# Two-layer transformer trunk: dilated and gated attention, gated feed-forward, RMS norms

A Trainium2 kernel in Tile, and a series of changes to it. Each change is traced through the code, then its result is given.

The kernel runs two layers over 512 tokens of width 1024, with `h` resident in SBUF and the large weights split into a high and a low part that `mm3` multiplies in three products. The first layer has three attention groups: group 0 looks at the own and the previous 128-row block, while groups 1 and 2 work on rows reordered by position modulo 4, one block per residue. `wide_proj` runs a projection in four weight steps and calls the functions of its `between` lists after each, so scores, softmax and transposes are interleaved with the matmuls. The second layer pipelines scores, normalisation, transposes and value products over units (j, i). Tile pools with shared tags (`t2` with 8 slots, `psp` with 8 banks) recycle memory, the kernel runs under `tc.manual_schedule()`, tiles of one tag are first written in the written order, and Tile derives the waits.

## The inputs

The reference program's inputs, by name, type and shape:

~~~text
x: float32 [1, 512, 1024]
norm_gains: float32 [2, 4, 1024]
w_qkv_a: float32 [1, 1024, 2304]
w_o_a: float32 [1, 768, 1024]
w_q_b: float32 [1, 1024, 1024]
w_o_b: float32 [1, 1024, 1024]
kv_norm: float32 [1024]
w_kvf: float32 [1024, 2064]
b_f: float32 [16]
w_up: float32 [2, 1024, 5632]
conv_w: float32 [2, 3, 5632]
conv_b: float32 [2, 5632]
w_down: float32 [2, 2816, 1024]
~~~

## The kernel

This version passes the check below. Parts that the changes do not touch are left out, as marked.

~~~python
from contextlib import ExitStack
from itertools import chain
import concourse.bass as bass
import concourse.tile as tile
from concourse import mybir
from concourse.masks import make_identity
from concourse._compat import with_exitstack
F32 = mybir.dt.float32
F32R = mybir.dt.float32r
BF16 = mybir.dt.bfloat16
AF = mybir.ActivationFunctionType
ALU = mybir.AluOpType
D = 1024
T = 512
NB = 4
KD = D // 128
HD = 64
DFF = 2816
NF = DFF // 128
EPS = 1e-6
NEG = -1e30
BIG = 3.0e38
PAIRS = tuple(range(2, 20, 2))
ND = NF // 2
LAST = 3
# ... lines 26 to 53 left out
    def minus(self):
        raw, pair = self.half_done[-1]
        self.nc.scalar.activation(pair[:, 1], raw, AF.Copy, scale=-1.0)
# ... lines 57 to 80 left out
    def high_added(self):
        self.high(True)
        self.low_added()
    def split(self, n):
        while self.n_split < min(n, len(self.pieces)):
            self.high()
            self.low()
    def get(self):
        self.n_get += 1
        self.split(self.n_get + self.ahead - 1)
        return self.ready.pop(self.n_get - 1)
@with_exitstack
def trunk_kernel(ctx, tc, x, norm_gains, w_qkv_a, w_o_a, w_q_b, w_o_b, kv_norm, w_kvf, b_f,
# ... lines 94 to 96 left out
    cst = ctx.enter_context(tc.tile_pool(name="cst", bufs=1))
    p8 = ctx.enter_context(tc.tile_pool(name="p8", bufs=16))
    p4 = ctx.enter_context(tc.tile_pool(name="p4", bufs=10))
    p2 = ctx.enter_context(tc.tile_pool(name="p2", bufs=8))
    sml = ctx.enter_context(tc.tile_pool(name="sml", bufs=6))
    psp = ctx.enter_context(tc.tile_pool(name="psp", bufs=8, space=bass.MemoryType.PSUM))
    def t8(shape, dt=F32, name="t8"):
        return p8.tile(shape, dt, tag="t8", name=name)
    def t4(shape, dt=F32, name="t4"):
        return p4.tile(shape, dt, tag="t4", name=name)
    def t2(shape, dt=F32, name="t2"):
        return p2.tile(shape, dt, tag="t2", name=name)
    def bank(shape, name="bank"):
        return psp.tile(shape, F32, tag="ps", name=name)
    def small(n, name):
        return sml.tile([128, n], F32, tag=name, name=name)
    xv, outv = x[0], out[0]
    def cols(w, k0, nk, c0, nc_):
        return w[k0 * 128:(k0 + nk) * 128, c0:c0 + nc_].rearrange("(k p) c -> p k c", p=128)
    wqkv = w_qkv_a[0]
    pieces = []
    def add(f):
        pieces.append(f)
# ... lines 120 to 132 left out
    def add_rows(w, chunks):
        for kc in chunks:
            add(lambda raw, kc=kc: [(raw, w[kc * 128:(kc + 1) * 128, :])])
    def add_cols(w, c):
        add(lambda raw, c=c: [(raw.rearrange("p (k c) -> p k c", k=8), cols(w, 0, 8, c, 128))])
    def add_block(w, q, c):
        add(lambda raw, q=q, c=c: [(raw.rearrange("p (k c) -> p k c", k=4), cols(w, 4 * q, 4, c, 256))])
# ... lines 140 to 176 left out
    W = Weights(nc, new_raw, lambda: t8([128, 2, 1024], F32R, name="w"), pieces)
    ctx.enter_context(tc.manual_schedule())
    h = cst.tile([128, NB, D], F32, name="h")
    def load_x(b):
        sp.dma_start(h[:, b, :], xv[b * 128:(b + 1) * 128, :])
    def load_gain(src, name):
        t = t4([128, D], name=name)
        sp.dma_start(t, bass.AP(tensor=src.tensor, offset=src.offset, ap=[[0, 128], [1, D]]))
        return t
    eps_t = cst.tile([128, 1], F32, name="eps_t")
    dve.memset(eps_t, EPS)
    g_row = sml.tile([8, 128], F32, tag="grow", name="g_row", bufs=1)
# ... lines 189 to 192 left out
    def warm_up(n):
        for i in range(n):
            pe.matmul(warm, zero[:, 0:128], zero, start=True, stop=True)
# ... lines 196 to 204 left out
    act.activation(sml.tile([128, 1], F32, tag="sd", name="warm"), eps_t, AF.Sqrt)
    ident = cst.tile([128, 128], F32, name="ident")
# ... lines 207 to 210 left out
    gcol0 = sml.tile([128, 8], F32, tag="gcol0", name="gcol0", bufs=1)
    dve.tensor_copy(gcol0, pg0)
    warm_up(5)
    def columns(*ks):
        return [gcol0[:, k:k + 1] for k in ks]
# ... lines 216 to 220 left out
    mask0 = cst.tile([128, 256], F32, name="mask0")
    mask2 = cst.tile([128, 128], F32, name="mask2")
# ... lines 223 to 227 left out
    same = cst.tile([128, 4], F32, name="same")
    def mm3(o, ah, al, bh, bl, first, last, shared=False):
        pe.matmul(o, ah, bh, start=first, stop=False, skip_group_check=shared)
        pe.matmul(o, ah, bl, start=False, stop=False, skip_group_check=shared)
        pe.matmul(o, al, bh, start=False, stop=last, skip_group_check=shared)
# ... lines 233 to 249 left out
    def by_half(gain):
        return [gain[:, s] for s in H2]
    class Mix:
        def __init__(self, gain):
            self.gain, self.st = gain, {}
        def half(self, b, n, hf, o):
            self.part(b, n, o, H2[hf], n == 1)
        def part(self, b, n, o, s, last):
            if n == 0:
                self.st[b] = (small(2, "ss"), t4([128, D], name="mix"), small(1, "sd"), small(1, "vr"))
            ss, m, sd, v = self.st[b]
            junk = t2([128, 512], BF16, name="junk")
            act.activation(junk[:, :s.stop - s.start], o, AF.Square, scale=1.0 / 32, accum_out=ss[:, n % 2:n % 2 + 1])
            if last:
                act.activation(sd, ss[:, n % 2:n % 2 + 1], AF.Sqrt, bias=v)
            elif n == 0:
                dve.tensor_scalar(v, ss[:, 0:1], EPS, None, ALU.add)
            else:
                dve.tensor_tensor(v, v, ss[:, n % 2:n % 2 + 1], ALU.add)
            dve.tensor_tensor(m[:, s], o, self.gain[:, s], ALU.mult)
        def add(self, b, parts=(slice(0, D),), done=None):
            _, m, sd, _ = self.st.pop(b)
            r = small(1, "rs")
            dve.reciprocal(r, sd)
            for s in parts:
                dve.scalar_tensor_tensor(h[:, b, s], m[:, s], r, h[:, b, s], ALU.mult, ALU.add)
                if done is not None:
                    done(s)
    def new_xT(name):
        hi = [t8([128, 4, T], F32R, name=f"{name}h{i}") for i in range(2)]
        lo = [t8([128, 4, T], F32R, name=f"{name}l{i}") for i in range(2)]
        return hi, lo
    def transpose_in(b, xn, xT):
        pts = []
        for i in range(2):
            pt = bank([128, 4, 128], name="xt_ps")
            for k in range(4):
                pe.transpose(pt[:, k, :], xn[:, (4 * i + k) * 128:(4 * i + k + 1) * 128], ident)
            pts.append(pt)
        s = slice(b * 128, b * 128 + 128)
        for i, pt in enumerate(pts):
            hi, lo = xT[0][i], xT[1][i]
            act.copy(hi[:, :, s], pt)
            dve.tensor_tensor(lo[:, :, s], pt, hi[:, :, s].bitcast(F32), ALU.subtract)
        def plain(v):
            for t, pt in zip(v, pts):
                act.copy(t[:, :, s], pt)
        return plain
    def xs(xT, kc, s):
        return xT[0][kc // 4][:, kc % 4, s], xT[1][kc // 4][:, kc % 4, s]
# ... lines 300 to 304 left out
    ALL, LO, HI = slice(0, 512), slice(0, 256), slice(256, 512)
    class Proj:
        def __init__(self, KC, R, get_act):
            self.KC, self.R, self.get_act = KC, R, get_act
            self.w, self.banks, self.done = {}, {}, set()
        def weight(self, kc):
            while len(self.w) <= kc:
                self.w[len(self.w)] = W.get()
            return self.w[kc]
        def step(self, kc, b, hf):
            ah, al = self.get_act(kc)
            w = self.weight(kc)
            s = slice(b * 128, b * 128 + 128)
            if kc == 0:
                self.banks[b, hf] = bank([128, 512], name="acc")
            mm3(self.banks[b, hf], ah[:, s], al[:, s], w[0][:, H2[hf]], w[1][:, H2[hf]], kc == 0, kc == self.KC - 1)
        def both(self, kc, b):
            if (kc, b) not in self.done:
                self.done.add((kc, b))
                for hf in range(2):
                    self.step(kc, b, hf)
        def finish(self, bd, ahead, hook=None):
            n = self.KC - self.R
            if hook is None:
                for kc in range(n):
                    for b in range(NB):
                        self.both(kc, b)
                    self.w[kc] = None
            else:
                self.weight(n - 1)
                for b in range(NB):
                    if b == 2:
                        hook()
                    for kc in range(n):
                        self.both(kc, b)
            for b in range(NB):
                for hf in range(2):
                    for i in range(self.R):
                        if b == 0 and hf == 0:
                            W.ahead = ahead + self.R - i
                        self.step(n + i, b, hf)
                    bd.half(b, hf, hf, self.banks[b, hf])
            W.ahead = 4
    class Boundary:
        order = (0, 1, 2, 3)
        narrow = False
        def __init__(self, gain_mix, gain_next, name):
            self.mix, self.gain_next, self.name = Mix(gain_mix), gain_next, name
            self.xn, self.r = {}, {}
            self.xT = None
        def half(self, i, n, hf, o):
            b = self.order[i]
            self.mix.half(b, n, hf, o)
            if n == 0:
                if i >= 2:
                    self.transpose(self.order[i - 2])
                if i >= 1:
                    self.norm(self.order[i - 1])
            else:
                self.mix.add(b)
        def norm(self, b):
            self.r[b] = rstd_h(b)
            self.xn[b] = normed(b, self.r[b], by_half(self.gain_next))
# ... lines 368 to 371 left out
    class SharedBoundary(Boundary):
        order = (2, 3, 0, 1)
        def __init__(self, gain_mix, gains, name):
            super().__init__(gain_mix, None, name)
            self.gains = gains
        def half(self, i, n, hf, o):
            b = self.order[i]
            self.mix.half(b, n, hf, o)
            if (i, n) == (3, 0):
                self.transpose(self.order[1], lambda: self.norm(self.order[2]))
            elif n == 0 and i >= 1:
                self.norm(self.order[i - 1])
            if n == 1:
                self.mix.add(b)
            if (i, n) == (2, 1):
                self.transpose(self.order[0])
        def norm(self, b):
            self.r[b] = rstd_h(b)
            self.xn[b] = xn = t4([128, D], name="xn")
            dve.tensor_scalar(xn, h[:, b, :], self.r[b], None, ALU.mult)
        def transpose(self, b, later=None):
            if self.xT is None:
                self.xT = new_xT(self.name)
                self.nT = [t8([128, 4, T], name=f"nT{i}") for i in range(2)]
            xn, s = self.xn.pop(b), slice(b * 128, b * 128 + 128)
            pts, xfs = [], []
            for i in range(2):
                pt = bank([128, 4, 128], name="xt_ps")
                for k in range(4):
                    pe.transpose(pt[:, k, :], xn[:, (4 * i + k) * 128:(4 * i + k + 1) * 128], ident)
                xf = t2([128, 4, 128], name="xf")
                dve.tensor_tensor(xf, pt, self.gains[:, 4 * i:4 * i + 4, None].to_broadcast([128, 4, 128]), ALU.mult)
                pts.append(pt)
                xfs.append(xf)
            for i, xf in enumerate(xfs):
                hi, lo = self.xT[0][i][:, :, s], self.xT[1][i][:, :, s]
                act.copy(hi, xf)
                dve.tensor_tensor(lo, xf, hi.bitcast(F32), ALU.subtract)
            if later is not None:
                later()
            for i, pt in enumerate(pts):
                act.copy(self.nT[i][:, :, s], pt)
        def second(self, xT, kc):
            n, g = self.nT[kc // 4][:, kc % 4, :], self.gains[:, 8 + kc:9 + kc]
            hi, lo = xs(xT, kc, ALL)
            act.activation(hi, n, AF.Identity, scale=g)
            dve.scalar_tensor_tensor(lo, n, g, hi.bitcast(F32), ALU.mult, ALU.subtract)
    class Final:
        order = (2, 3, 0, 1)
        narrow = True
        def __init__(self, gain_mix):
            self.mix = Mix(gain_mix)
        def out(self, b):
            self.mix.add(b, H2, lambda s: sp.dma_start(outv[b * 128:(b + 1) * 128, s], h[:, b, s]))
        def half(self, i, n, hf, o):
            self.mix.half(self.order[i], n, hf, o)
            if n:
                self.out(self.order[i])
        def part(self, b, n, o, c0):
            self.mix.part(b, n, o, slice(c0, c0 + o.shape[-1]), n == 2)
            if n == 2:
                self.out(b)
    def first_products(bd, n, begin):
        bd.norm(3)
        outs = [bank([128, T], name="first") for _ in range(n)]
        ws = []
        for i, o in enumerate(outs):
            ws.append(W.get())
            feat_mm(ws[i], bd.xT, o, LO)
            if i == 0:
                W.ahead, W.ahead_dma = 1, 2
                plain = bd.transpose(2)
            if i == 1:
                begin()
                v = [t8([128, 4, T], name=f"xsum{i}") for i in range(2)]
                plain(v)
            if i == 2:
                for t, hi, lo in zip(v, *bd.xT):
                    dve.tensor_tensor(t[:, :, LO], hi[:, :, LO].bitcast(F32), lo[:, :, LO].bitcast(F32), ALU.add)
                bd.transpose(3)(v)
        for w, o in zip(ws, outs):
            feat_mm(w, bd.xT, o, HI)
        return outs, v
    def load_conv(l):
        rows = t2([44, 4, 128], name="cv_rows")
        for j in range(3):
            sp.dma_start(rows[:, j, :], conv_w[l, j].rearrange("(c p) -> c p", p=128))
        sp.dma_start(rows[:, 3, :], conv_b[l].rearrange("(c p) -> c p", p=128))
        return rows
    def conv_columns(rows):
        pc = bank([128, 4, 44], name="cv_ps")
        for j in range(4):
            pe.transpose(pc[:, j, :], rows[:, j, :], ident[:44, :44])
        cp = sml.tile([128, 4, 44], F32, tag="conv", name="conv", bufs=1)
        dve.tensor_copy(cp, pc)
        return cp
# ... lines 468 to 490 left out
    def in_one():
        t = t8([128, 2, 1024], name="dsums")
        return t[:, 0], t[:, 1]
    def in_two():
        return [t4([128, 1024], name="dsums") for _ in range(2)]
    def ffn(l, bd, cp, nxt, gain, ahead):
# ... lines 497 to 504 left out
        class Chunk:
            def __init__(self, c, banks, room=None):
                self.c, self.banks, self.room = c, banks, room
# ... lines 508 to 515 left out
            def gelu(self):
                act.activation(self.bb[:, 0, :], self.bb[:, 0, :], AF.Gelu_apprx_tanh)
            def product(self):
                c = self.c
                if c - 1 in hc:
                    pool.dma_start(hD[c - 1], hc.pop(c - 1))
                hc[c] = t2([128, T], name="hc")
                dve.tensor_tensor(hc[c], self.bb[:, 0, :], self.bb[:, 1, :], ALU.mult)
                del self.bb
        xT = None
        XA, XB = [], []
# ... lines 527 to 540 left out
        def X(i):
            return xT[0][i], xT[1][i]
        class Pair:
            def __init__(self, c):
                self.c, self.t, self.f = c, {}, {}
            def take(self, *keys):
                self.f.update(zip(keys, W.take(len(keys))))
            def add(self, key, a, b, op, out=None):
                f = self.f
                f[key] = out if out is not None else t4([128, 1024], name="wsum")
                dve.tensor_tensor(f[key], f[a], f[b], op)
            def s1(self):
                self.add("S1", "A21", "A22", ALU.add)
            def s3(self):
                self.add("S3", "A11", "A21", ALU.subtract, self.f["A21"])
            def s2(self):
                self.add("S2", "S1", "A11", ALU.subtract, self.f["A11"])
            def s4(self, out=None):
                self.add("S4", "A12", "S2", ALU.subtract, out)
# ... lines 560 to 565 left out
            def low(self, key):
                w = self.t[key]
                dve.tensor_tensor(w[:, 1], self.f[key], w[:, 0].bitcast(F32), ALU.subtract)
# ... lines 569 to 572 left out
            def new_banks(self):
                return [bank([128, T], name="up") for _ in range(2)]
            def at(self, banks, s):
                return [o[:, s] for o in banks]
            def keep(self, banks, s):
                t = t2([128, 2, 256], name="csum")
                for i, o in enumerate(banks):
                    act.copy(t[:, i], o[:, s])
                return t
            def p_1(self):
                self.G = self.new_banks()
                self.prod("A11", self.at(self.G, HI), X(0), LO, True)
            def keep_1(self):
                self.k1 = self.keep(self.G, HI)
            def p_7(self):
                self.V = self.new_banks()
                self.prod("S3", self.at(self.V, LO), XA, HI, True)
            def keep_7(self):
                self.k7 = self.keep(self.V, LO)
            def p_6(self):
                self.prod("S2", self.at(self.G, HI), XB, HI)
            def keep_2(self):
                self.k2 = self.keep(self.G, HI)
            def p_4(self):
                self.prod("A22", self.at(self.V, LO), XB, LO)
            def p_5(self):
                self.prod("S1", self.at(self.G, HI), XA, LO)
            def p_2(self):
                self.prod("A12", self.at(self.G, LO), X(1), LO)
            def p_3(self):
                self.prod("S4", self.at(self.G, HI), X(1), HI)
# ... lines 604 to 623 left out
        H = slice(0, 512), slice(512, 1024)
# ... lines 625 to 642 left out
        def pair_lows(j):
            for w, r in zip(one[j], raws.pop(j)):
                dve.tensor_tensor(w[:, 1], r, w[:, 0].bitcast(F32), ALU.subtract)
# ... lines 646 to 669 left out
        def product_of(o, a, q, w, c, bp, first=False):
            s = slice(q * 256 + bp * 128, q * 256 + bp * 128 + 128)
            mm3(o, a[0][:, s], a[1][:, s], w[0][:, c], w[1][:, c], first, False, True)
# ... lines 673 to 679 left out
        def combine_one(bp):
# ... lines 681 to 687 left out
            dve.tensor_tensor(d, d, u3, ALU.add)
        def p_11(j, bp, part=slice(0, 512)):
            product_of(db[bp, 0][:, part], two[j][0], 1, two[j][1], part, bp)
        def p_21(j, bp):
            product_of(db[bp + 2, 0], two[j][0], 2, two[j][2], H[0], bp)
        def p_12(j, bp):
            product_of(db[bp, 1], two[j][0], 0, two[j][1], H[1], bp)
        def p_1(j, bp):
            p_11(j, bp)
            p_12(j, bp)
        def run(steps):
            for _ in steps:
                pass
# ... lines 701 to 768 left out
        def half_mm(o, w, x, s, start):
            for k in range(4):
                mm3(o, w[:, 0, k, :], w[:, 1, k, :], x[0][:, k, s], x[1][:, k, s], start and k == 0, k == 3, True)
# ... lines 772 to 778 left out
        def begin():
            p.take("A11", "A12")
            p.high("A11", True)
# ... lines 782 to 817 left out
        for i, p in enumerate(pairs):
# ... lines 819 to 854 left out
            p.sum_3()
            if n and prev:
                n.s3()
            if prev:
                b.tap(1)
            if n:
                n.high("A22", True)
                n.p_1()
            else:
# ... lines 864 to 866 left out
            p.sum_4()
            if n and prev:
                n.high("S3")
            if prev:
                b.gelu()
            if n:
                n.high("S1", True)
            if prev:
                p.p_2()
# ... lines 876 to 889 left out
            if n2:
                n2.take("A11")
                n2.high("A11", True)
            if n:
                n.low("S3")
# ... lines 895 to 938 left out
    st0 = sml.tile([128, 4, 8], F32, tag="st0", name="st0", bufs=1)
    st = sml.tile([128, 3, 4, 8], F32, tag="st", name="st", bufs=1)
    xT = new_xT("xa")
    xP = new_xT("xp")
    rt = sml.tile([128, 2, 4], F32, tag="rt", name="rt", bufs=1)
    rd = tc.dram_tile([T], F32, name="rd")
    def rstd0(b):
        ss, sd = small(1, "s1"), small(1, "sd")
        junk = t2([128, D], BF16, name="junk")
        act.activation(junk, h[:, b, :], AF.Square, scale=1.0 / 32, accum_out=ss)
        act.activation(sd, ss, AF.Sqrt, bias=eps_t)
        dve.reciprocal(rt[:, 0, b:b + 1], sd)
    def factors_out():
        pool.dma_start(rd.rearrange("(b p) -> p b", p=128), rt[:, 0])
    def factors_in():
        pool.dma_start(rt[:, 1], rd.rearrange("(l r) -> l r", r=4))
    def factor(g, b):
        return rt[:, min(g, 1), b:b + 1]
    def by_fourth(a, spec="p k (l r) -> p k r l"):
        return a.rearrange(spec, r=4)
# ... lines 959 to 965 left out
    def ax(g, b, kc):
        return xs(xP if g else xT, kc, slice(b * 128, b * 128 + 128))
    qks, qkT, PT, V = {}, {}, {}, {}
    def qk_post(g, b, o):
        if b == 0:
            qks[g] = t8([128, 4, 8, HD], name=f"qk{g}")
        qk = qks[g][:, b]
        act.activation(qk.rearrange("p a d -> p (a d)"), o, AF.Identity, scale=factor(g, b))
        tu = t2([128, 2, 8, 16], name="tu")
        rb = 4 * min(g, 1) + b
        c2 = rp[:, rb, None, 0:16].to_broadcast([128, 8, 16])
        s_lo = rp[:, rb, None, 16:24].to_broadcast([128, 8, 8])
        s_hi = rp[:, rb, None, 24:32].to_broadcast([128, 8, 8])
        pool.tensor_tensor(tu[:, 0], qk[:, :, 0:16], c2, ALU.mult)
        pool.tensor_tensor(tu[:, 1, :, 0:8], qk[:, :, 8:16], s_lo, ALU.mult)
        pool.tensor_tensor(tu[:, 1, :, 8:16], qk[:, :, 0:8], s_hi, ALU.mult)
        pool.tensor_tensor(qk[:, :, 0:16], tu[:, 0], tu[:, 1], ALU.add)
    def qk_transpose(g, b):
        qk = qks[g][:, b].rearrange("p a d -> p (a d)")
        o = bank([128, 4, 128], name="qkT_ps")
        for i in range(4):
            pe.transpose(o[:, i, :], qk[:, i * 128:(i + 1) * 128], ident)
        if b == 0:
            qkT[g] = t8([128, 4, 4, 128], name=f"qkT{g}")
        dve.tensor_copy(qkT[g][:, b], o)
    P = {}
    def softmax(g, b, hd, s, mask, p):
        keep = st[:, g, b] if g else st0[:, b]
        dve.tensor_tensor_reduce(p, s, mask, -0.125, BIG, ALU.add, ALU.min, keep[:, hd:hd + 1])
        act.activation(p, p, AF.Exp, bias=keep[:, hd:hd + 1], scale=-1.0, accum_out=keep[:, 4 + hd:5 + hd])
    def scores(g, b):
        q = qkT[g]
        k0 = 0 if (g == 0 and b) else 1
        n = 256 if g == 0 else 128
        p = None
        for hh in range(2):
            hs_ = slice(64 * hh, 64 * hh + 64)
            o = bank([128, 2, n], name="s_ps")
            for pr in range(2):
                if g == 0:
                    ov = o[:, pr, k0 * 128:].rearrange("p (k c) -> p k c", c=128)
                    pe.matmul(ov, q[hs_, b, pr, :], q[hs_, b - 1 + k0:b + 1, 2 + pr, :], start=True, stop=True)
                else:
                    pe.matmul(o[:, pr, :], q[hs_, b, pr, :], q[hs_, b, 2 + pr, :], start=True, stop=True)
            if g == 0 or hh == 0:
                p = t2([128, 512 // n, n], name="p")
                P[g, b, hh] = p
            for pr in range(2):
                if g == 0:
                    softmax(g, b, 2 * pr + hh, o[:, pr, k0 * 128:], mask0[:, k0 * 128:], p[:, pr, k0 * 128:])
                else:
                    softmax(g, b, 2 * pr + hh, o[:, pr, :], mask0[:, 128:256] if g == 1 else mask2,
                            p[:, 2 * hh + pr, :])
    def p_transpose(g, b):
        if b == 0:
            PT[g] = [t8([128, 4, 4, 128], name=f"PT{g}_{i}") for i in range(2 if g == 0 else 1)]
        for pr in range(len(PT[g])):
            p = P.pop((g, b, pr))
            o = bank([128, 4, 128], name="pT_ps")
            js = [0, 1, 2, 3] if (g or b) else [1, 3]
            pf = p.rearrange("p a c -> p (a c)")
            for j in js:
                pe.transpose(o[:, j, :], pf[:, j * 128:(j + 1) * 128], ident)
            if len(js) == 4:
                act.copy(PT[g][pr][:, b], o)
            else:
                for j in js:
                    act.copy(PT[g][pr][:, b, j], o[:, j, :])
    sd = tc.dram_tile([T, 8], F32, name="sd")
    def stat_out():
        sp.dma_start(sd.rearrange("(b p) c -> p b c", p=128), st0)
    def stat_in():
        sp.dma_start(st[:, 0], sd.rearrange("(l r) c -> l r c", r=4))
    fac = {}
    def factors():
        m, l = st[:, :, :, 0:4], st[:, :, :, 4:8]
        mn = sml.tile([128, 4, 4], F32, tag="f_mn", name="f_mn", bufs=1)
        f = sml.tile([128, 3, 4, 4], F32, tag="f_f", name="f_f", bufs=1)
        w = sml.tile([128, 3, 4, 4], F32, tag="f_w", name="f_w", bufs=1)
        dve.tensor_tensor(mn, m[:, 0], m[:, 1], ALU.min)
        dve.tensor_tensor(mn, mn, m[:, 2], ALU.min)
        dve.tensor_tensor(f, mn[:, None].to_broadcast([128, 3, 4, 4]), m, ALU.subtract)
        act.activation(f, f, AF.Exp)
# ... lines 1049 to 1056 left out
    ow = {}
    def pv(g, pr):
        o = bank([128, T], name="o_ps")
        for b in range(4):
            for hh in range(2):
                hd = 2 * pr + hh
                ov = o[64 * hh:64 * hh + 64, b * 128:(b + 1) * 128]
                vs = slice(hd * 64, hd * 64 + 64)
                if g == 0:
                    ks = [0, 1] if b else [1]
                    for k in ks:
                        pe.matmul(ov, V[g][:, b - 1 + k, vs], PT[g][hh][:, b, 2 * pr + k, :],
                                  start=k == ks[0], stop=k == 1)
                else:
                    pe.matmul(ov, V[g][:, b, vs], PT[g][0][:, b, 2 * hh + pr, :], start=True, stop=True)
        ow[g, pr] = t = t2([128, T], name="ow")
        if g == 0:
            act.copy(t, o)
        else:
            act.copy(t.rearrange("p (l r) -> p r l", r=4), o.rearrange("p (r l) -> p r l", r=4))
    OT = {}
    def weigh(g, pr):
        fb = bank([128, 4, 128], name="f_ps")
        for r in range(4):
            pe.transpose(fb[:, r, :], fac[g][:, r, 2 * pr:2 * pr + 2, :].rearrange("p h d -> p (h d)"), ident)
        t = ow[g, pr].rearrange("p (l r) -> p r l", r=4)
        dve.tensor_tensor(t, t, fb, ALU.mult)
    def combine(g, pr):
        t = ow.pop((g, pr))
        if pr == 0:
            OT[g] = t8([128, 2, 2, T], F32R, name=f"OT{g}")
        act.copy(OT[g][:, 0, pr, :], t)
        dve.tensor_tensor(OT[g][:, 1, pr, :], t, OT[g][:, 0, pr, :].bitcast(F32), ALU.subtract)
    def v_proj0(between):
        banks = []
        ws = [[t.rearrange("p (k c) -> p k c", k=4) for t in W.get()] for _ in range(2)]
        for b in range(4):
            if b % 2 == 0:
                banks.append(bank([128, 2, 256], name="v_ps"))
            for kc in range(KD):
                wh, wl = ws[kc // 4]
                ah, al = ax(0, b, kc)
                mm3(banks[b // 2][:, b % 2, :], ah, al, wh[:, kc % 4, :], wl[:, kc % 4, :],
                    kc == 0, kc == KD - 1)
            if b == 1:
                V[0] = t4([128, 4, 256], name="V0")
            if b % 2:
                for i in range(2):
                    act.activation(V[0][:, b - 1 + i, :], banks[b // 2][:, i], AF.Identity, scale=factor(0, b - 1 + i))
                for f in between[b // 2]:
                    f()
    def later(f, *a):
        return lambda: f(*a)
    L = later
    W.ahead = 1
    ws, qk_banks = {}, {}
    def transposed0(b):
        pts = []
        for i in range(2):
            pt = bank([128, 4, 128], name="xt_ps")
            for k in range(4):
                pe.transpose(pt[:, k, :], h[:, b, (4 * i + k) * 128:(4 * i + k + 1) * 128], ident)
            pts.append(pt)
        return pts
    def high0(b, pts, i):
        act.copy(xT[0][i][:, :, b * 128:b * 128 + 128], pts[i])
    def low0(b, pts, i):
        s = slice(b * 128, b * 128 + 128)
        dve.tensor_tensor(xT[1][i][:, :, s], pts[i], xT[0][i][:, :, s].bitcast(F32), ALU.subtract)
    def qk0(b, *kcs):
# ... lines 1127 to 1169 left out
    dve.tensor_scalar(same, same, -NEG, NEG, ALU.mult, ALU.add)
    dve.tensor_tensor(mask2.rearrange("p (a c) -> p a c", c=4),
                      mask0[:, 128:256].rearrange("p (a c) -> p a c", c=4),
                      same[:, None, :].to_broadcast([128, 32, 4]), ALU.add)
    qk0(1, 6, 7)
# ... lines 1175 to 1186 left out
    qk_post(0, 3, qk_banks[3])
    sums = down_sums([(1, 6), (1, 7)], in_two, sp, 1, 3)
    next(sums)
    reorder((2, 3), (0,), pool.tensor_copy)
    factors_in()
    def wide_proj(g, name, post, between):
        banks = [bank([128, T], name=name) for _ in range(4)]
        for s in range(4):
            w = W.get()
            wh, wl = (t.rearrange("p (k c) -> p k c", k=2) for t in w)
            for b in range(4):
                for k in range(2):
                    kc = 2 * s + k
                    ah, al = ax(g, b, kc)
                    mm3(banks[b], ah, al, wh[:, k, :], wl[:, k, :], kc == 0, kc == KD - 1)
                if s == 3:
                    post(g, b, banks[b])
            for f in between[s]:
                f()
            next(down0, None)
    def v_post(g, b, o):
        if b == 0:
            for i in (1, 2):
                V[i] = t4([128, 4, 256], name=f"V{i}")
        act.activation(V[1][:, b, :], o[:, 0:256], AF.Identity, scale=factor(1, b))
        dve.tensor_scalar(V[2][:, b, :], o[:, 256:512], factor(2, b), None, ALU.mult)
    down0 = down_sums([*[(0, j) for j in range(ND)], (1, 8)], in_one, sp, 1, 1)
    v_proj0([[L(reorder, (2, 3), (1,), act.copy), L(qk_transpose, 0, 0), L(qk_transpose, 0, 1), L(next, down0)],
             [L(qk_transpose, 0, 2), L(qk_transpose, 0, 3), L(scores, 0, 0), L(scores, 0, 1), L(next, sums), L(next, down0)]])
    wide_proj(1, "qk_ps", qk_post, [
        [L(p_transpose, 0, 0)],
        [L(scores, 0, 2), L(scores, 0, 3), L(p_transpose, 0, 1), L(next, sums)],
        [L(p_transpose, 0, 2), L(next, sums)],
        [stat_out, L(p_transpose, 0, 3), L(next, sums)]])
    wide_proj(2, "qk_ps", qk_post, [
        [L(qk_transpose, 1, 0), L(qk_transpose, 1, 1), L(next, sums)],
        [L(qk_transpose, 1, 2), L(scores, 1, 0), L(scores, 1, 1)],
        [L(qk_transpose, 1, 3), L(p_transpose, 1, 0)],
        [L(scores, 1, 2), L(scores, 1, 3), L(p_transpose, 1, 1), stat_in]])
    W.ahead = 3
    wide_proj(1, "v_ps", v_post, [
        [L(qk_transpose, 2, 0), L(qk_transpose, 2, 1), L(p_transpose, 1, 2)],
        [L(qk_transpose, 2, 2), L(qk_transpose, 2, 3), L(scores, 2, 0), L(scores, 2, 1), L(p_transpose, 1, 3)],
        [L(scores, 2, 2), L(scores, 2, 3), L(p_transpose, 2, 0)],
        [factors, L(p_transpose, 2, 1), L(p_transpose, 2, 2), L(p_transpose, 2, 3)]])
    for g in range(2):
        for pr in range(2):
            pv(g, pr)
    weigh(0, 0)
    weigh(0, 1)
    combine(0, 0)
    pv(2, 0)
    pv(2, 1)
    weigh(1, 0)
    combine(0, 1)
    weigh(1, 1)
    combine(1, 0)
    weigh(2, 0)
    combine(1, 1)
    weigh(2, 1)
    rows = load_conv(0)
    grow = t2([16, 128], name="g_rows")
    sp.dma_start(grow[0:8, :], kv_norm.rearrange("(k p) -> k p", p=128))
    sp.dma_start(grow[8:16, :], norm_gains[1, 0].rearrange("(k p) -> k p", p=128))
    gcol = sml.tile([128, 16], F32, tag="gcol", name="gcol", bufs=1)
    cp = []
    def late():
        combine(2, 0)
        combine(2, 1)
        cp.append(conv_columns(rows))
        pg = bank([128, 16], name="g_ps")
        pe.transpose(pg, grow, ident[:16, :16])
        dve.tensor_copy(gcol, pg)
    bd = Boundary(load_gain(norm_gains[0, 1], "gain01"), load_gain(norm_gains[0, 2], "gain02"), "xb")
    Proj(6, 4, lambda kc: (OT[kc // 2][:, 0, kc % 2, :], OT[kc // 2][:, 1, kc % 2, :])).finish(bd, 4, late)
    wf = t2([128, 8, 16], name="wf")
    sp.dma_start(wf, w_kvf[:, 2048:2064].rearrange("(k p) c -> p k c", p=128))
    wfp = sml.tile([128, 8, 48], F32R, tag="wfp", name="wfp", bufs=1)
# ... lines 1265 to 1267 left out
    bfc = sml.tile([16, 1], F32, tag="bfc", name="bfc", bufs=1)
# ... lines 1269 to 1272 left out
    def halves(hh):
        own = slice(64 * hh, 64 * hh + 64)
        return own, slice(64 - 64 * hh, 128 - 64 * hh)
    def keys(c):
        o = bank([128, T], name="k_ps")
# ... lines 1278 to 1284 left out
        for hh in range(2):
            own, other = halves(hh)
            dve.tensor_tensor(ts[hh][other], o[own], ts[hh][own].bitcast(F32), ALU.subtract)
    c8 = t2([16, T], name="c8")
    def gates():
        fo = bank([48, T], name="f_ps")
        for kc in range(KD):
            for part in range(2):
                pe.matmul(fo, wfp[:, kc, :], xs(bd2.xT, kc, ALL)[part], start=kc + part == 0,
                          stop=kc + part == KD)
        z = t2([16, T], name="z")
        act.activation(z, fo[0:16], AF.Identity, bias=bfc)
        dve.tensor_tensor(z, fo[32:48], z, ALU.add)
        yield
        u = t2([16, T], name="u")
        e = t2([16, T], name="e")
        dve.tensor_scalar(u, z, -1.0, None, ALU.mult)
        dve.tensor_tensor(u, u, z, ALU.min)
# ... lines 1303 to 1306 left out
        dve.tensor_scalar(z, z, 0.0, None, ALU.min)
        lg = t2([16, T], name="lg")
        act.activation(lg, u, AF.Ln)
        dve.reciprocal(u, u)
# ... lines 1311 to 1320 left out
    def values(banks, w, s, blocks):
        for b in blocks:
            for k in range(2):
                kc = 2 * s + k
                ah, al = xs(bd2.xT, kc, slice(b * 128, b * 128 + 128))
                mm3(banks[b], ah, al, w[0][:, k, :], w[1][:, k, :], kc == 0, kc == KD - 1)
    def value_weight():
        return [t.rearrange("p (k c) -> p k c", k=2) for t in W.get()]
    def keep_values(hf, b, o):
        if hf not in Vt:
            Vt[hf] = t8([128, 4, 512], name=f"Vt{hf}")
        (act.copy if b % 2 else dve.tensor_copy)(Vt[hf][:, b, :], o)
    down1 = down_sums([(1, j) for j in range(6)], in_two, pool, 1, 0)
    first, second = bd2.order[:2], bd2.order[2:]
    gate = gates()
    banks = {b: bank([128, 512], name="v_ps") for b in bd2.order}
    wv = []
    W.ahead = 1
    for sp_, b in [(sp_, b) for b in bd2.order for sp_ in (0, 2)]:
        if len(wv) < 4:
            wv += [value_weight(), value_weight()]
# ... lines 1342 to 1353 left out
    del wv
    next(down1)
    cks = {}
    def load_ck(j):
# ... lines 1358 to 1392 left out
    for c in range(8):
# ... lines 1394 to 1399 left out
        if 1 <= c <= 5:
            next(gate)
        if c in (0, 1):
            next(down1)
        if c == 6:
            sp.dma_start(cd, c8)
    cqp = bank([128, 4, 16], name="cq_ps")
    for b in range(4):
        pe.transpose(cqp[:, b, :], c8[:, b * 128:(b + 1) * 128], ident[:16, :16])
    cq = sml.tile([128, 4, 16], F32, tag="cq", name="cq", bufs=1)
    dve.tensor_copy(cq, cqp)
    banks = [bank([128, 512], name="v_ps") for _ in range(4)]
    for s in range(4):
        values(banks, value_weight(), s, range(4))
        next(down1, None)
        if s == 0:
            W.ahead = 2
# ... lines 1417 to 1438 left out
    def f_scores(j, i):
        n = (i + 1) * 128
        nn = max(n, 256)
        if i < 2:
            o = bank([128, 2, 256], name="s_ps")
            s = [o[:, hh] for hh in range(2)]
        else:
            s = [bank([128, T], name="s_ps") for _ in range(2)]
        for hh in range(2):
            hd = 2 * j + hh
            k = kst[hd // 4][:, hd % 4, :nn]
            for m in range(2):
                pe.matmul(s[hh][:, :nn], qT[j][:, m, hh, i * 128:(i + 1) * 128], k, start=m == 0, stop=m == 1)
        return s
    def f_exp(j, i, s):
# ... lines 1454 to 1471 left out
    def f_transpose(j, i):
        p, _ = prob.pop((j, i))
        for hh in range(2):
            if i >= 2 or hh == 0:
                o = bank([128, 4, 128], name="pT_ps")
                t = t2([128, 4, 128], name="pT")
            k0 = (i + 1) * hh if i < 2 else 0
            for k in range(i + 1):
                pe.transpose(o[:, k0 + k, :], p[:, hh, k * 128:(k + 1) * 128], ident)
            if i >= 2 or hh == 1:
                act.copy(t[:, :k0 + i + 1], o[:, :k0 + i + 1])
            pT[j, i, hh] = t[:, k0:k0 + i + 1]
    ops = {}
    OTb = {}
    def f_pv(j, i):
# ... lines 1487 to 1489 left out
        for k in range(i + 1):
            for hh in range(2):
                hd = 2 * j + hh
                pe.matmul(o[64 * hh:64 * hh + 64, i * 128:(i + 1) * 128],
                          Vt[hd // 8][:, k, (hd % 8) * 64:(hd % 8) * 64 + 64], pT[j, i, hh][:, k, :],
                          start=k == 0, stop=k == i)
# ... lines 1496 to 1502 left out
    def f_out_low(j):
        o, t = ops.pop(j), OTb[j // 2]
        dve.tensor_tensor(t[:, 1, j % 2, :], o, t[:, 0, j % 2, :].bitcast(F32), ALU.subtract)
# ... lines 1506 to 1515 left out
    N = len(units)
    pv_next = 0
    down1 = down_sums([(1, 9), (1, 10)], in_one, pool, 2, 0)
    for n in range(N + 3):
        live = n < N
        if live:
            j, i = units[n]
            if i == 0 and j + 1 < 8:
                load_ck(j + 1)
            if (j, i) == (6, 0):
                W.ahead_dma = 2
                W.load(W.n_split + 3)
            s = f_scores(j, i)
        if 1 <= n <= N:
            f_norm(*units[n - 1])
        if live:
            f_exp(j, i, s)
            if n + 1 < N:
                f_bias(*units[n + 1])
            if i == 1:
                q_low(j + 1)
                if 2 <= j < 6:
                    W.minus()
                    W.low_added()
            if i == 2 and j < 2 or (j, i) >= (6, 2):
                W.low()
            if i == 3 and j:
                f_out_low(j - 1)
            q_part(j + 1 + (i > 0), (i + 3) % 4)
            if (j, i) in ((7, 1), (7, 2)):
                next(down1)
        if 2 <= n < N + 2:
            f_transpose(*units[n - 2])
        if n >= N + 3 - len(fill):
            po.both(*fill[n - N - 3 + len(fill)])
        if n % 4 == 2 or n == N:
            while pv_next < n - 2:
                ju, iu = units[pv_next]
                pv_next += 1
                f_pv(ju, iu)
                if iu == 3:
                    f_out_high(ju)
        if live and i == 0:
            q_high(j + 1)
        if live and (i == (j < 2) if j < 6 else (j, i) >= (6, 1) and W.n_split < wo + 4):
            W.high()
    for _ in range(2):
        next(down1)
    f_out_low(7)
    W.ahead, W.ahead_dma = 4, 2
    cp = conv_columns(load_conv(1))
    bd = Boundary(load_gain(norm_gains[1, 1], "gain11"), load_gain(norm_gains[1, 2], "gain12"), "xc")
    po.finish(bd, 4)
    ffn(1, bd, cp, Final(None), norm_gains[1, 3], 0)
_INS = ["x", "norm_gains", "w_qkv_a", "w_o_a", "w_q_b", "w_o_b", "kv_norm", "w_kvf", "b_f",
        "w_up", "conv_w", "conv_b", "w_down"]
_OUTS = [((1, 512, 1024), "float32")]
def _rope_table():
    import numpy as np
    inv = np.float32(500000.0) ** (-np.arange(0, 16, 2, dtype=np.float32) / np.float32(16))
    ang = np.arange(T, dtype=np.float32)[:, None] * inv.astype(np.float32)[None, :]
    c, s = np.cos(ang), np.sin(ang)
    t = np.concatenate([c, c, -s, s], axis=1).astype(np.float32)
    n = np.arange(T)
    g1 = n.reshape(128, 4).T.reshape(-1)
    return np.ascontiguousarray(t[np.concatenate([n, g1])].reshape(8, 128, 32).transpose(1, 0, 2))
def kernel(**inputs):
# ... lines 1583 to 1590 left out
    for name, a in vals:
        arrays[f"in_{name}_dram"] = a
        args.append(nc.dram_tensor(f"in_{name}_dram", a.shape, _mybir.dt.from_np(a.dtype), kind="ExternalInput").ap())
    for i, (shape, dtype) in enumerate(_OUTS):
        dt = _mybir.dt.from_np(_np.dtype(dtype))
        args.append(nc.dram_tensor(f"out_{i}_dram", shape, dt, kind="ExternalOutput").ap())
# ... lines 1597 to 1601 left out
~~~

## The check

Each version is built for the chip and then run in the instruction-level simulator with its race detector on. The run must end, and the outputs must be finite and agree with the reference within bounds. A version can fail by a data race (a PSUM bank conflict among them), a semaphore race, a deadlock, NaN or inf, wrong values, a read of memory that it has not written, or a refusal by the build. The simulator fills memory that was never written with NaN and refuses most reads of bytes that still belong to an earlier tile. Tile gives a tile its slot at its first write; tiles of one tag take their slots in the order in which the code first writes them, while other ready work may be reordered; a deadlock over slots is found when the kernel is built.

## Change 1, to the kernel above

~~~diff
--- before.py
+++ after.py
@@ -1548,7 +1548,7 @@
             f_transpose(*units[n - 2])
         if n >= N + 3 - len(fill):
             po.both(*fill[n - N - 3 + len(fill)])
-        if n % 4 == 2 or n == N:
+        if n % 4 == 2:
             while pv_next < n - 2:
                 ju, iu = units[pv_next]
                 pv_next += 1
~~~

The change drops the extra drain of pending `f_pv` calls at `n == N`, so they now run only on passes where `n % 4 == 2`. Two things are to be checked: whether a remaining pass issues `f_pv` for every unit and `f_out_high(7)` before `f_out_low(7)`, and whether the `pT` tiles now held longer leave `t2` slots for every later first write.

`j + 1 < 8` and the four 128-row blocks of `T` give 32 units, (j, i) at index 4 * j + i, so N is 32 and n runs from 0 to 34. Pass 30 drains `pv_next < 28`. Pass 34 meets 34 % 4 == 2 and drains `pv_next < 32`, that is units 28 to 31, the last of which was transposed in pass 33. Unit 31 is (7, 3), so `f_out_high(7)` follows there, and `f_out_low(7)` stands after the loop. Every unit is issued, in order.

`f_transpose` first writes one `pT` tile for i below 2 and two for i of 2 or 3. Units 28 to 31 therefore hold 1 + 1 + 2 + 2 = 6 of the eight `t2` slots. Pass 30 already holds seven before its drain: six of j = 6 and that of (7, 0).

`f_norm` in pass 32 precedes the drain's place, so it meets an unchanged two tiles. From pass 32 `live` is false, so `f_exp` and `f_bias` are not called, and `load_conv(1)` comes after pass 34's `f_pv` calls. The slots suffice.

Verdict: it passes the check.

Result: the version passed the check.

## Change 2, on top of change 1

~~~diff
--- before.py
+++ after.py
@@ -425,10 +425,12 @@
             self.mix.add(b, H2, lambda s: sp.dma_start(outv[b * 128:(b + 1) * 128, s], h[:, b, s]))
         def half(self, i, n, hf, o):
             self.mix.half(self.order[i], n, hf, o)
-            if n:
+            if n and i != NB - 2:
                 self.out(self.order[i])
         def part(self, b, n, o, c0):
             self.mix.part(b, n, o, slice(c0, c0 + o.shape[-1]), n == 2)
+            if n == 0:
+                self.out(self.order[NB - 2])
             if n == 2:
                 self.out(b)
     def first_products(bd, n, begin):
@@ -995,27 +997,31 @@
         act.activation(p, p, AF.Exp, bias=keep[:, hd:hd + 1], scale=-1.0, accum_out=keep[:, 4 + hd:5 + hd])
     def scores(g, b):
         q = qkT[g]
-        k0 = 0 if (g == 0 and b) else 1
-        n = 256 if g == 0 else 128
-        p = None
+        k0 = 0 if b else 1
         for hh in range(2):
             hs_ = slice(64 * hh, 64 * hh + 64)
-            o = bank([128, 2, n], name="s_ps")
+            o = bank([128, 2, 256], name="s_ps")
             for pr in range(2):
-                if g == 0:
-                    ov = o[:, pr, k0 * 128:].rearrange("p (k c) -> p k c", c=128)
-                    pe.matmul(ov, q[hs_, b, pr, :], q[hs_, b - 1 + k0:b + 1, 2 + pr, :], start=True, stop=True)
-                else:
-                    pe.matmul(o[:, pr, :], q[hs_, b, pr, :], q[hs_, b, 2 + pr, :], start=True, stop=True)
-            if g == 0 or hh == 0:
-                p = t2([128, 512 // n, n], name="p")
-                P[g, b, hh] = p
+                ov = o[:, pr, k0 * 128:].rearrange("p (k c) -> p k c", c=128)
+                pe.matmul(ov, q[hs_, b, pr, :], q[hs_, b - 1 + k0:b + 1, 2 + pr, :], start=True, stop=True)
+            P[g, b, hh] = p = t2([128, 2, 256], name="p")
             for pr in range(2):
-                if g == 0:
-                    softmax(g, b, 2 * pr + hh, o[:, pr, k0 * 128:], mask0[:, k0 * 128:], p[:, pr, k0 * 128:])
-                else:
-                    softmax(g, b, 2 * pr + hh, o[:, pr, :], mask0[:, 128:256] if g == 1 else mask2,
-                            p[:, 2 * hh + pr, :])
+                softmax(g, b, 2 * pr + hh, o[:, pr, k0 * 128:], mask0[:, k0 * 128:], p[:, pr, k0 * 128:])
+    def score_row(g):
+        q, banks = qkT[g], {}
+        for c in (0, 2):
+            for hh in range(2):
+                hs_ = slice(64 * hh, 64 * hh + 64)
+                banks[c, hh] = o = bank([128, 2, 2, 128], name="s_ps")
+                for b in (c, c + 1):
+                    for pr in range(2):
+                        pe.matmul(o[:, b - c, pr, :], q[hs_, b, pr, :], q[hs_, b, 2 + pr, :], start=True, stop=True)
+        for b in range(4):
+            P[g, b, 0] = p = t2([128, 4, 128], name="p")
+            for hh in range(2):
+                for pr in range(2):
+                    softmax(g, b, 2 * pr + hh, banks[b // 2 * 2, hh][:, b % 2, pr, :],
+                            mask0[:, 128:256] if g == 1 else mask2, p[:, 2 * hh + pr, :])
     def p_transpose(g, b):
         if b == 0:
             PT[g] = [t8([128, 4, 4, 128], name=f"PT{g}_{i}") for i in range(2 if g == 0 else 1)]
@@ -1214,15 +1220,15 @@
     v_proj0([[L(reorder, (2, 3), (1,), act.copy), L(qk_transpose, 0, 0), L(qk_transpose, 0, 1), L(next, down0)],
              [L(qk_transpose, 0, 2), L(qk_transpose, 0, 3), L(scores, 0, 0), L(scores, 0, 1), L(next, sums), L(next, down0)]])
     wide_proj(1, "qk_ps", qk_post, [
-        [L(p_transpose, 0, 0)],
-        [L(scores, 0, 2), L(scores, 0, 3), L(p_transpose, 0, 1), L(next, sums)],
+        [L(p_transpose, 0, 0), L(p_transpose, 0, 1)],
+        [L(scores, 0, 2), L(scores, 0, 3), L(next, sums)],
         [L(p_transpose, 0, 2), L(next, sums)],
         [stat_out, L(p_transpose, 0, 3), L(next, sums)]])
     wide_proj(2, "qk_ps", qk_post, [
         [L(qk_transpose, 1, 0), L(qk_transpose, 1, 1), L(next, sums)],
-        [L(qk_transpose, 1, 2), L(scores, 1, 0), L(scores, 1, 1)],
-        [L(qk_transpose, 1, 3), L(p_transpose, 1, 0)],
-        [L(scores, 1, 2), L(scores, 1, 3), L(p_transpose, 1, 1), stat_in]])
+        [L(qk_transpose, 1, 2), L(qk_transpose, 1, 3)],
+        [L(score_row, 1)],
+        [L(p_transpose, 1, 0), L(p_transpose, 1, 1), stat_in]])
     W.ahead = 3
     wide_proj(1, "v_ps", v_post, [
         [L(qk_transpose, 2, 0), L(qk_transpose, 2, 1), L(p_transpose, 1, 2)],
~~~

The change defers one `Final` block's output into `part`, restricts `scores` to the two-block form, adds `score_row`, calls it for group 1, and moves some transposes. Two things are to be checked: whether `score_row(1)`'s four `s_ps` banks fit in `psp` beside `wide_proj`'s four, and whether `scores(2, b)` fills `P[2, b, 0]` with the four heads under `mask2` that `p_transpose` reads.

`wide_proj(2, "qk_ps", ...)` first writes its four banks at s = 0, and `score_row(1)` runs at s = 2. Each `bank([128, 2, 2, 128], ...)` is 2048 bytes per partition, one bank, so 4 + 4 fills the eight of `psp`. The preceding `qkT_ps` banks are emptied by `dve.tensor_copy(qkT[g][:, b], o)`, and the `softmax` calls wait for nothing issued later. The banks fit.

The lists still hold `L(scores, 2, 0)` to `L(scores, 2, 3)`. `scores` now treats every g alike: keys from blocks b - 1 and b, `mask0` and never `mask2`, and one tile per hh. `P[2, b, 0]` thus holds heads 0 and 2 only, two key blocks each.

`PT[2]` has one tile, so `p_transpose(2, b)` pops just `P[2, b, 0]`, and `pv` takes chunk `2 * hh + pr` for head 2 * pr + hh. Head 2 gets head 0's weights, and heads 1 and 3 get head 2's. For row 0, k0 = 1 also leaves chunks 0 and 2 to the slot's leftovers, but mask and heads are already lost in `scores`. Group 2's output is wrong.

Verdict: it gives wrong values.

Result: the version gave wrong values.

~~~text
output 0 (1, 512, 1024): relative error 5.921e-01 (under 2e-2 is asked for); farthest at (0, 3, 959): 2.7747585773468018 for -5.797028541564941
~~~

## Change 3, on top of change 1

~~~diff
--- before.py
+++ after.py
@@ -425,10 +425,12 @@
             self.mix.add(b, H2, lambda s: sp.dma_start(outv[b * 128:(b + 1) * 128, s], h[:, b, s]))
         def half(self, i, n, hf, o):
             self.mix.half(self.order[i], n, hf, o)
-            if n:
+            if n and i != NB - 2:
                 self.out(self.order[i])
         def part(self, b, n, o, c0):
             self.mix.part(b, n, o, slice(c0, c0 + o.shape[-1]), n == 2)
+            if n == 0:
+                self.out(self.order[NB - 2])
             if n == 2:
                 self.out(b)
     def first_products(bd, n, begin):
@@ -995,27 +997,31 @@
         act.activation(p, p, AF.Exp, bias=keep[:, hd:hd + 1], scale=-1.0, accum_out=keep[:, 4 + hd:5 + hd])
     def scores(g, b):
         q = qkT[g]
-        k0 = 0 if (g == 0 and b) else 1
-        n = 256 if g == 0 else 128
-        p = None
+        k0 = 0 if b else 1
         for hh in range(2):
             hs_ = slice(64 * hh, 64 * hh + 64)
-            o = bank([128, 2, n], name="s_ps")
+            o = bank([128, 2, 256], name="s_ps")
             for pr in range(2):
-                if g == 0:
-                    ov = o[:, pr, k0 * 128:].rearrange("p (k c) -> p k c", c=128)
-                    pe.matmul(ov, q[hs_, b, pr, :], q[hs_, b - 1 + k0:b + 1, 2 + pr, :], start=True, stop=True)
-                else:
-                    pe.matmul(o[:, pr, :], q[hs_, b, pr, :], q[hs_, b, 2 + pr, :], start=True, stop=True)
-            if g == 0 or hh == 0:
-                p = t2([128, 512 // n, n], name="p")
-                P[g, b, hh] = p
+                ov = o[:, pr, k0 * 128:].rearrange("p (k c) -> p k c", c=128)
+                pe.matmul(ov, q[hs_, b, pr, :], q[hs_, b - 1 + k0:b + 1, 2 + pr, :], start=True, stop=True)
+            P[g, b, hh] = p = t2([128, 2, 256], name="p")
             for pr in range(2):
-                if g == 0:
-                    softmax(g, b, 2 * pr + hh, o[:, pr, k0 * 128:], mask0[:, k0 * 128:], p[:, pr, k0 * 128:])
-                else:
-                    softmax(g, b, 2 * pr + hh, o[:, pr, :], mask0[:, 128:256] if g == 1 else mask2,
-                            p[:, 2 * hh + pr, :])
+                softmax(g, b, 2 * pr + hh, o[:, pr, k0 * 128:], mask0[:, k0 * 128:], p[:, pr, k0 * 128:])
+    def score_row(g):
+        q, banks = qkT[g], {}
+        for c in (0, 2):
+            for hh in range(2):
+                hs_ = slice(64 * hh, 64 * hh + 64)
+                banks[c, hh] = o = bank([128, 2, 2, 128], name="s_ps")
+                for b in (c, c + 1):
+                    for pr in range(2):
+                        pe.matmul(o[:, b - c, pr, :], q[hs_, b, pr, :], q[hs_, b, 2 + pr, :], start=True, stop=True)
+        for b in range(4):
+            P[g, b, 0] = p = t2([128, 4, 128], name="p")
+            for hh in range(2):
+                for pr in range(2):
+                    softmax(g, b, 2 * pr + hh, banks[b // 2 * 2, hh][:, b % 2, pr, :],
+                            mask0[:, 128:256] if g == 1 else mask2, p[:, 2 * hh + pr, :])
     def p_transpose(g, b):
         if b == 0:
             PT[g] = [t8([128, 4, 4, 128], name=f"PT{g}_{i}") for i in range(2 if g == 0 else 1)]
@@ -1214,8 +1220,8 @@
     v_proj0([[L(reorder, (2, 3), (1,), act.copy), L(qk_transpose, 0, 0), L(qk_transpose, 0, 1), L(next, down0)],
              [L(qk_transpose, 0, 2), L(qk_transpose, 0, 3), L(scores, 0, 0), L(scores, 0, 1), L(next, sums), L(next, down0)]])
     wide_proj(1, "qk_ps", qk_post, [
-        [L(p_transpose, 0, 0)],
-        [L(scores, 0, 2), L(scores, 0, 3), L(p_transpose, 0, 1), L(next, sums)],
+        [L(p_transpose, 0, 0), L(p_transpose, 0, 1)],
+        [L(scores, 0, 2), L(scores, 0, 3), L(next, sums)],
         [L(p_transpose, 0, 2), L(next, sums)],
         [stat_out, L(p_transpose, 0, 3), L(next, sums)]])
     wide_proj(2, "qk_ps", qk_post, [
@@ -1226,9 +1232,9 @@
     W.ahead = 3
     wide_proj(1, "v_ps", v_post, [
         [L(qk_transpose, 2, 0), L(qk_transpose, 2, 1), L(p_transpose, 1, 2)],
-        [L(qk_transpose, 2, 2), L(qk_transpose, 2, 3), L(scores, 2, 0), L(scores, 2, 1), L(p_transpose, 1, 3)],
-        [L(scores, 2, 2), L(scores, 2, 3), L(p_transpose, 2, 0)],
-        [factors, L(p_transpose, 2, 1), L(p_transpose, 2, 2), L(p_transpose, 2, 3)]])
+        [L(qk_transpose, 2, 2), L(qk_transpose, 2, 3), L(p_transpose, 1, 3), L(score_row, 2)],
+        [],
+        [factors, L(p_transpose, 2, 0), L(p_transpose, 2, 1), L(p_transpose, 2, 2), L(p_transpose, 2, 3)]])
     for g in range(2):
         for pr in range(2):
             pv(g, pr)
~~~

The change defers one `Final` block's output into `part`, restricts `scores` to the two-block form, adds `score_row`, calls it for group 2, and moves some transposes. Two things are to be checked: whether `scores(1, b)` writes all of `P[1, b, 0]` in the layout `p_transpose(1, b)` reads, and whether `score_row(2)`'s four `s_ps` banks fit in `psp` beside `wide_proj`'s four.

`L(scores, 1, 0)` to `L(scores, 1, 3)` still stand in the lists of `wide_proj(2, ...)`, while `scores` now has a single form. It takes keys from `b - 1 + k0:b + 1` and creates `P[g, b, hh]` for each hh. `P[1, b, 0]` therefore holds hh = 0 alone: chunks 0 and 1 are head 0 on the previous and own block, chunks 2 and 3 are head 2 likewise. Blocks of group 1 are residues, so block b - 1 is not a neighbour at all.

`PT[1]` has one tile, so `p_transpose(1, b)` pops only `P[1, b, 0]`. `pv` then reads chunk `2 * hh + pr` against `V[g][:, b, vs]`: head 0 gets its weights for another residue, head 2 gets head 0's, heads 1 and 3 get head 2's. With b = 0, chunks 0 and 2 are not even written, yet `js` has all four; the layout is wrong before that read. Group 1's result is wrong.

`score_row(2)` adds four one-bank tiles to the four `v_ps` banks, eight in all, and its `softmax` calls free them. That place holds.

Verdict: it gives wrong values.

Result: the version gave wrong values.

~~~text
output 0 (1, 512, 1024): relative error 6.783e-01 (under 2e-2 is asked for); farthest at (0, 5, 853): -1.483198881149292 for 7.369770050048828
~~~

## Change 4, on top of change 1

This one passes the check and is taken as given; later changes start from it.

~~~diff
--- before.py
+++ after.py
@@ -425,10 +425,12 @@
             self.mix.add(b, H2, lambda s: sp.dma_start(outv[b * 128:(b + 1) * 128, s], h[:, b, s]))
         def half(self, i, n, hf, o):
             self.mix.half(self.order[i], n, hf, o)
-            if n:
+            if n and i != NB - 2:
                 self.out(self.order[i])
         def part(self, b, n, o, c0):
             self.mix.part(b, n, o, slice(c0, c0 + o.shape[-1]), n == 2)
+            if n == 0:
+                self.out(self.order[NB - 2])
             if n == 2:
                 self.out(b)
     def first_products(bd, n, begin):
@@ -995,27 +997,31 @@
         act.activation(p, p, AF.Exp, bias=keep[:, hd:hd + 1], scale=-1.0, accum_out=keep[:, 4 + hd:5 + hd])
     def scores(g, b):
         q = qkT[g]
-        k0 = 0 if (g == 0 and b) else 1
-        n = 256 if g == 0 else 128
-        p = None
+        k0 = 0 if b else 1
         for hh in range(2):
             hs_ = slice(64 * hh, 64 * hh + 64)
-            o = bank([128, 2, n], name="s_ps")
+            o = bank([128, 2, 256], name="s_ps")
             for pr in range(2):
-                if g == 0:
-                    ov = o[:, pr, k0 * 128:].rearrange("p (k c) -> p k c", c=128)
-                    pe.matmul(ov, q[hs_, b, pr, :], q[hs_, b - 1 + k0:b + 1, 2 + pr, :], start=True, stop=True)
-                else:
-                    pe.matmul(o[:, pr, :], q[hs_, b, pr, :], q[hs_, b, 2 + pr, :], start=True, stop=True)
-            if g == 0 or hh == 0:
-                p = t2([128, 512 // n, n], name="p")
-                P[g, b, hh] = p
+                ov = o[:, pr, k0 * 128:].rearrange("p (k c) -> p k c", c=128)
+                pe.matmul(ov, q[hs_, b, pr, :], q[hs_, b - 1 + k0:b + 1, 2 + pr, :], start=True, stop=True)
+            P[g, b, hh] = p = t2([128, 2, 256], name="p")
             for pr in range(2):
-                if g == 0:
-                    softmax(g, b, 2 * pr + hh, o[:, pr, k0 * 128:], mask0[:, k0 * 128:], p[:, pr, k0 * 128:])
-                else:
-                    softmax(g, b, 2 * pr + hh, o[:, pr, :], mask0[:, 128:256] if g == 1 else mask2,
-                            p[:, 2 * hh + pr, :])
+                softmax(g, b, 2 * pr + hh, o[:, pr, k0 * 128:], mask0[:, k0 * 128:], p[:, pr, k0 * 128:])
+    def score_row(g):
+        q, banks = qkT[g], {}
+        for c in (0, 2):
+            for hh in range(2):
+                hs_ = slice(64 * hh, 64 * hh + 64)
+                banks[c, hh] = o = bank([128, 2, 2, 128], name="s_ps")
+                for b in (c, c + 1):
+                    for pr in range(2):
+                        pe.matmul(o[:, b - c, pr, :], q[hs_, b, pr, :], q[hs_, b, 2 + pr, :], start=True, stop=True)
+        for b in range(4):
+            P[g, b, 0] = p = t2([128, 4, 128], name="p")
+            for hh in range(2):
+                for pr in range(2):
+                    softmax(g, b, 2 * pr + hh, banks[b // 2 * 2, hh][:, b % 2, pr, :],
+                            mask0[:, 128:256] if g == 1 else mask2, p[:, 2 * hh + pr, :])
     def p_transpose(g, b):
         if b == 0:
             PT[g] = [t8([128, 4, 4, 128], name=f"PT{g}_{i}") for i in range(2 if g == 0 else 1)]
@@ -1214,21 +1220,21 @@
     v_proj0([[L(reorder, (2, 3), (1,), act.copy), L(qk_transpose, 0, 0), L(qk_transpose, 0, 1), L(next, down0)],
              [L(qk_transpose, 0, 2), L(qk_transpose, 0, 3), L(scores, 0, 0), L(scores, 0, 1), L(next, sums), L(next, down0)]])
     wide_proj(1, "qk_ps", qk_post, [
-        [L(p_transpose, 0, 0)],
-        [L(scores, 0, 2), L(scores, 0, 3), L(p_transpose, 0, 1), L(next, sums)],
+        [L(p_transpose, 0, 0), L(p_transpose, 0, 1)],
+        [L(scores, 0, 2), L(scores, 0, 3), L(next, sums)],
         [L(p_transpose, 0, 2), L(next, sums)],
         [stat_out, L(p_transpose, 0, 3), L(next, sums)]])
     wide_proj(2, "qk_ps", qk_post, [
         [L(qk_transpose, 1, 0), L(qk_transpose, 1, 1), L(next, sums)],
-        [L(qk_transpose, 1, 2), L(scores, 1, 0), L(scores, 1, 1)],
-        [L(qk_transpose, 1, 3), L(p_transpose, 1, 0)],
-        [L(scores, 1, 2), L(scores, 1, 3), L(p_transpose, 1, 1), stat_in]])
+        [L(qk_transpose, 1, 2), L(qk_transpose, 1, 3)],
+        [L(score_row, 1)],
+        [L(p_transpose, 1, 0), L(p_transpose, 1, 1), stat_in]])
     W.ahead = 3
     wide_proj(1, "v_ps", v_post, [
         [L(qk_transpose, 2, 0), L(qk_transpose, 2, 1), L(p_transpose, 1, 2)],
-        [L(qk_transpose, 2, 2), L(qk_transpose, 2, 3), L(scores, 2, 0), L(scores, 2, 1), L(p_transpose, 1, 3)],
-        [L(scores, 2, 2), L(scores, 2, 3), L(p_transpose, 2, 0)],
-        [factors, L(p_transpose, 2, 1), L(p_transpose, 2, 2), L(p_transpose, 2, 3)]])
+        [L(qk_transpose, 2, 2), L(qk_transpose, 2, 3), L(p_transpose, 1, 3), L(score_row, 2)],
+        [],
+        [factors, L(p_transpose, 2, 0), L(p_transpose, 2, 1), L(p_transpose, 2, 2), L(p_transpose, 2, 3)]])
     for g in range(2):
         for pr in range(2):
             pv(g, pr)
~~~

## Change 5, on top of change 4

~~~diff
--- before.py
+++ after.py
@@ -425,12 +425,10 @@
             self.mix.add(b, H2, lambda s: sp.dma_start(outv[b * 128:(b + 1) * 128, s], h[:, b, s]))
         def half(self, i, n, hf, o):
             self.mix.half(self.order[i], n, hf, o)
-            if n and i != NB - 2:
+            if n:
                 self.out(self.order[i])
         def part(self, b, n, o, c0):
             self.mix.part(b, n, o, slice(c0, c0 + o.shape[-1]), n == 2)
-            if n == 0:
-                self.out(self.order[NB - 2])
             if n == 2:
                 self.out(b)
     def first_products(bd, n, begin):
@@ -1220,21 +1218,21 @@
     v_proj0([[L(reorder, (2, 3), (1,), act.copy), L(qk_transpose, 0, 0), L(qk_transpose, 0, 1), L(next, down0)],
              [L(qk_transpose, 0, 2), L(qk_transpose, 0, 3), L(scores, 0, 0), L(scores, 0, 1), L(next, sums), L(next, down0)]])
     wide_proj(1, "qk_ps", qk_post, [
-        [L(p_transpose, 0, 0), L(p_transpose, 0, 1)],
-        [L(scores, 0, 2), L(scores, 0, 3), L(next, sums)],
+        [L(p_transpose, 0, 0)],
+        [L(scores, 0, 2), L(scores, 0, 3), L(p_transpose, 0, 1), L(next, sums)],
         [L(p_transpose, 0, 2), L(next, sums)],
         [stat_out, L(p_transpose, 0, 3), L(next, sums)]])
     wide_proj(2, "qk_ps", qk_post, [
         [L(qk_transpose, 1, 0), L(qk_transpose, 1, 1), L(next, sums)],
-        [L(qk_transpose, 1, 2), L(qk_transpose, 1, 3)],
-        [L(score_row, 1)],
-        [L(p_transpose, 1, 0), L(p_transpose, 1, 1), stat_in]])
+        [L(qk_transpose, 1, 2), L(scores, 1, 0), L(scores, 1, 1)],
+        [L(qk_transpose, 1, 3), L(p_transpose, 1, 0)],
+        [L(scores, 1, 2), L(scores, 1, 3), L(p_transpose, 1, 1), stat_in]])
     W.ahead = 3
     wide_proj(1, "v_ps", v_post, [
         [L(qk_transpose, 2, 0), L(qk_transpose, 2, 1), L(p_transpose, 1, 2)],
-        [L(qk_transpose, 2, 2), L(qk_transpose, 2, 3), L(p_transpose, 1, 3), L(score_row, 2)],
-        [],
-        [factors, L(p_transpose, 2, 0), L(p_transpose, 2, 1), L(p_transpose, 2, 2), L(p_transpose, 2, 3)]])
+        [L(qk_transpose, 2, 2), L(qk_transpose, 2, 3), L(scores, 2, 0), L(scores, 2, 1), L(p_transpose, 1, 3)],
+        [L(scores, 2, 2), L(scores, 2, 3), L(p_transpose, 2, 0)],
+        [factors, L(p_transpose, 2, 1), L(p_transpose, 2, 2), L(p_transpose, 2, 3)]])
     for g in range(2):
         for pr in range(2):
             pv(g, pr)
@@ -1554,7 +1552,7 @@
             f_transpose(*units[n - 2])
         if n >= N + 3 - len(fill):
             po.both(*fill[n - N - 3 + len(fill)])
-        if n % 4 == 2:
+        if n % 4 == 2 or n == N:
             while pv_next < n - 2:
                 ju, iu = units[pv_next]
                 pv_next += 1
~~~

The change restores the earlier `Final`, the `wide_proj` step lists and the `n == N` drain, while leaving the bodies of `scores` and `score_row` as they are. Two things are to be checked: whether the drain at `n == N` reads only `pT` tiles that `f_transpose` has written, and whether `scores(g, b)` for groups 1 and 2 gives `P[g, b, 0]` the layout and mask `p_transpose` expects.

The drain at n == N runs in pass 32 of 0 to 34, since (j, i) with eight j and four i make 32 units. It takes `pv_next < 30`, that is units 28 and 29. `f_transpose(*units[n - 2])` issued them in passes 30 and 31, and it stands above the drain in each pass, so both have their `pT` tiles. This place holds.

The lists again hold `L(scores, 1, b)` and `L(scores, 2, b)`, and `score_row` is no longer called. The body of `scores` has no branch on g: `k0 = 0 if b else 1`, `mask0` throughout, and a tile per hh. `P[g, b, 0]` is heads 0 and 2 over blocks b - 1 and b; heads 1 and 3 go to `P[g, b, 1]`, which `p_transpose` never pops for g above 0.

`pv` reads chunk `2 * hh + pr` for head 2 * pr + hh, so head 2 gets head 0's weights, and heads 1 and 3 get head 2's. Group 2 also misses `mask2`. For b = 0 chunks 0 and 2 are unwritten besides, but `scores` has misplaced the heads before that read. Both groups give wrong numbers.

Verdict: it gives wrong values.

Result: the version gave wrong values.

~~~text
output 0 (1, 512, 1024): relative error 8.480e-01 (under 2e-2 is asked for); farthest at (0, 284, 933): 5.004375457763672 for -5.5360188484191895
~~~
